# Transformer with a 32-expert mixture layer followed by two branched attention layers

A Trainium2 kernel in Tile, and a series of changes to it. Each change is traced through the code, then its result is given.

The kernel runs a recurrent and attention mixer, then a top-two mixture of 32 experts, then two layers with several attention branches. In the mixture part, `slots` turns the routing ranks into token lists of `CAP` = 64 rows per expert, and a Python loop unrolled over 16 expert pairs gathers rows of `u2_d` into `xgs`, transposes them on TensorE, multiplies by the streamed weights and adds the placed results to `h1`. `more` handles tokens beyond the first 64 of an expert with four nested `tc.If` blocks (64, 192, 320, 448), each holding a `tc.For_i` over the experts. Most SBUF tiles come from tags with a fixed number of slots in `NB`, and PSUM tiles from the tags `mm`, `tr` and `po`. Tile derives the waits between engines and DMAs from the accesses to each tile, and a slot is reused once its earlier tile has had its last access.

## The inputs

The reference program's inputs, by name, type and shape:

~~~text
x: float32 [1, 512, 1024]
c: float32 [1, 1024]
w_mod: float32 [1, 1024, 6144]
b_mod: float32 [1, 6144]
norm1_g: float32 [1, 1024]
w_in: float32 [1, 1024, 6472]
conv_w: float32 [1, 4, 1280]
conv_b: float32 [1, 1280]
w_rg_a: float32 [1, 10, 128, 128]
b_rg_a: float32 [1, 1280]
w_rg_x: float32 [1, 10, 128, 128]
b_rg_x: float32 [1, 1280]
lru_lambda: float32 [1, 1280]
kv_norm_g: float32 [1, 256]
w_uk: float32 [1, 256, 8, 128]
w_uv: float32 [1, 256, 8, 128]
w_rnn_out: float32 [1, 1280, 1024]
w_att_out: float32 [1, 1024, 1024]
w_out: float32 [1, 1024, 1024]
norm2_g: float32 [1, 1024]
w_group: float32 [1, 1024, 4]
b_group: float32 [1, 4]
w_expert: float32 [1, 1024, 32]
b_expert: float32 [1, 32]
moe_w1: float32 [1, 32, 1024, 512]
moe_w3: float32 [1, 32, 1024, 512]
moe_w2: float32 [1, 32, 512, 1024]
final_g: float32 [1024]
ln_in_g_2: float32 [1024]
ln_in_b_2: float32 [1024]
w_in_2: float32 [2, 1024, 6816]
b_gate_2: float32 [2, 3072]
na_rpb_2: float32 [2, 8, 15, 31]
diff_lambda_2: float32 [2, 4, 64]
diff_subln_g_2: float32 [2, 128]
mla_q_norm_g_2: float32 [2, 384]
mla_kv_norm_g_2: float32 [2, 256]
w_mla_qb_2: float32 [2, 384, 768]
w_mla_kvb_2: float32 [2, 256, 1024]
w_branch_2: float32 [2, 3, 512, 1024]
w_out_2: float32 [2, 1024, 1024]
ln1_g_2: float32 [2, 1024]
ln1_b_2: float32 [2, 1024]
w_ffn_in_2: float32 [2, 1024, 5632]
w_ffn_out_2: float32 [2, 2816, 1024]
ln2_g_2: float32 [2, 1024]
ln2_b_2: float32 [2, 1024]
~~~

## The kernel

This version passes the check below. Parts that the changes do not touch are left out, as marked.

~~~python
import math
from contextlib import ExitStack
import numpy as np
import concourse.bass as bass
import concourse.tile as tile
from concourse import mybir
from concourse.bass import ds
F32 = mybir.dt.float32
F32R = mybir.dt.float32r
BF16 = mybir.dt.bfloat16
I32 = mybir.dt.int32
AF = mybir.ActivationFunctionType
OP = mybir.AluOpType
AX = mybir.AxisListType.X
PSUM = bass.MemoryType.PSUM
DRAM = bass.MemoryType.DRAM
T = 512
D = 1024
NEG = -1e30
ALPHA = 4.0 ** 0.25
D_FF = 2816
SHIFT = 20.0
# ... lines 23 to 53 left out
def build(ctx, tc, I, out, dbg=None):
    nc = tc.nc
    V, S, G, PE = nc.vector, nc.scalar, nc.gpsimd, nc.tensor
    cp = ctx.enter_context(tc.tile_pool(name="cp", bufs=1))
    sb = ctx.enter_context(tc.tile_pool(name="sb", bufs=1))
    pp = ctx.enter_context(tc.tile_pool(name="pp", bufs=1, space=PSUM))
    dr = ctx.enter_context(tc.tile_pool(name="dr", bufs=1, space=DRAM))
    load = nc.sync.dma_start
    NB = dict(PG=24, PT=6, SG=5, SA=7, LO=4, RAW=3, WH=3, WL=3, SM=24)
    uid = [0]
    def t_(shape, dt, tag, name):
        uid[0] += 1
        return sb.tile(shape, dt, tag=tag, bufs=NB[tag], name=f"{name}_{uid[0]}")
    def pg(name, dt=F32R, shape=(128, 2, 512)):
        return t_(list(shape), dt, "PG", name)
    def pt_(name, dt=F32R, shape=(128, 2, 512)):
        return t_(list(shape), dt, "PT", name)
# ... lines 71 to 94 left out
    def sg(name, w=512, dt=F32):
        return t_([128, w], dt, "SG", name)
    def sa(name, w=512, dt=F32):
        return t_([128, w], dt, "SA", name)
    def sm(name, w, dt=F32):
        return t_([128, w], dt, "SM", name)
    def mmp(name, tag="mm"):
        uid[0] += 1
        return pp.tile([128, 512], F32, tag=tag, bufs=dict(mm=4, tr=3, po=1)[tag], name=f"{name}_{uid[0]}")
    def trp(name):
        return mmp(name, "tr")
    def const(name, shape, dt=F32):
        return cp.tile(list(shape), dt, name=name)
    def f(ap):
        return ap.bitcast(F32)
    def split(hi, lo, src, eng=None):
        S.copy(hi, src)
        (eng or V).tensor_tensor(lo, src, f(hi), OP.subtract)
    def split_sb(hi, lo, src):
        V.tensor_copy(hi, src)
        V.tensor_tensor(lo, src, f(hi), OP.subtract)
# ... lines 116 to 170 left out
    def bn_part(src, st=None, j=0, k=1):
        if st is None:
            st = sm("bst", 6 * k)
        V.bn_stats(st[:, 6 * j:6 * j + 6], src)
        return st
    def bn_done(st):
        mv = sm("bmv", 2)
        V.bn_aggr(mv, st.rearrange("p (a b) -> p a b", b=6))
        return mv
    def bn(src, n):
        k = -(-n // 512)
        st = None
        for j in range(k):
            st = bn_part(src[:, j * 512:min(n, j * 512 + 512)], st, j, k)
        return bn_done(st)
    def rms_stat(src, n, eps):
        return rms_of(bn(src, n), eps)
    def rms_of(mv, eps):
        v = sm("msq", 1)
        V.scalar_tensor_tensor(v, mv[:, 0:1], mv[:, 0:1], mv[:, 1:2], OP.mult, OP.add)
        V.tensor_scalar(v, v, eps, None, OP.add)
        return rsqrt(v, 1)
    def ln_stat(mv, v):
        r = rsqrt(v, 1)
        nm = sm("bnm", 1)
        V.scalar_tensor_tensor(nm, mv[:, 0:1], -1.0, r, OP.mult, OP.mult)
        return r, nm
    def transposed(tiles, name, evac):
        w = tiles[0].shape[1]
        for k in range(w // 128):
            b = trp(f"{name}{k}")
            for i in range(4):
                PE.transpose(b[:, i * 128:(i + 1) * 128], tiles[i][:, k * 128:(k + 1) * 128], ident)
            evac(k, b)
# ... lines 205 to 226 left out
    def mm3(ps, l, r, start, stop):
        mmk(ps, [(l, r)], start, stop)
    def mmk(ps, pairs, start, stop):
        for n, (l, r) in enumerate(pairs):
            PE.matmul(ps, l[0], r[1], start=start and n == 0, stop=False)
            PE.matmul(ps, l[1], r[0], start=False, stop=False)
        for n, (l, r) in enumerate(pairs):
            PE.matmul(ps, l[0], r[0], start=False, stop=stop and n == len(pairs) - 1)
    def stacked_k(src, name, view=lambda t: t):
        p = pg(name)
        for m in range(2):
            own, other = slice(64 * m, 64 * m + 64), slice(64 - 64 * m, 128 - 64 * m)
            S.copy(view(p[own, m]), src[own])
            V.tensor_tensor(view(p[other, m]), src[own], f(view(p[own, m])), OP.subtract)
        return p
# ... lines 242 to 251 left out
    def mm_stacked(ps, q, k, m, cols):
        PE.matmul(ps, q[1][:, m, cols], k, start=True, stop=False)
        PE.matmul(ps, q[0][:, m, cols], k, start=False, stop=True)
    class FM:
        def __init__(self, W, xs, base, end, eng=None):
            self.eng = eng
            self.W, self.xs, self.base, self.end = W, xs, base, end
            self.kgs = groups(len(xs), 8)
            self.cur = -1
# ... lines 261 to 273 left out
        def early(self, cols, name="fm"):
# ... lines 275 to 284 left out
            return [ps for ps, _, _ in o]
        def tile(self, c0, w=128, name="fm"):
            o = self.fetch(c0)
            ps = mmp(name)
            kt = len(self.xs)
            for (k0, g), raw in zip(self.kgs, self.raws):
                hi = t_([128, g, w], F32R, "WH", "wh")
                lo = t_([128, g, w], F32R, "WL", "wl")
                split(hi, lo, raw[:, :, o:o + w], self.eng)
                xs = self.xs[k0:k0 + g]
                mmk(ps[0:w, :], [((hi[:, k], lo[:, k]), (x[:, 0], x[:, 1])) for k, x in enumerate(xs)],
                    k0 == 0, k0 + g == kt)
            return ps
    class TM:
# ... lines 299 to 308 left out
        def fetch(self, k0):
            n, g = self.n, self.size[k0]
            if k0 not in self.raw:
                self.raw[k0] = t_([128, g, n], F32, "RAW", "raw")
                load(self.raw[k0], self.W[k0 * 128:(k0 + g) * 128, self.c0:self.c0 + n].rearrange("(k p) n -> p k n", p=128))
            return self.raw[k0]
        def piece(self, p, page=None):
# ... lines 316 to 323 left out
            return k0 + k1, g1, hi, lo
        def prepare(self):
            if self.first is None:
                self.first = [self.piece(p) for p in self.pieces[:self.lead]]
            return self
        def run(self, xs, evac, nxt=None):
            n, kt = self.n, self.kt
            pss = [None] * 4
            def products(i, k, g, hi, lo):
                if pss[i] is None:
                    pss[i] = mmp(f"{self.name}{i}")
                tk = slice(i * 128, (i + 1) * 128)
                mmk(pss[i][:, 0:n], [((xs[k + m][:, 0, tk], xs[k + m][:, 1, tk]), (hi[:, m], lo[:, m])) for m in range(g)],
                    k == 0, k + g == kt)
            end = len(self.pieces) - self.tail
            self.prepare()
            if self.lead:
                for i in range(4):
# ... lines 342 to 357 left out
    def dense_tm_g(xs, W, c0, n, evac, name="tm", **k):
        yield from TM(len(xs), W, c0, n, name, **k).run(xs, evac)
    def lagging(gen, later, lag=1):
        for _ in gen:
            while len(later) > lag:
                later.pop(0)()
        while later:
            later.pop(0)()
    def dense_tm(*a, **k):
        for _ in dense_tm_g(*a, **k):
            pass
# ... lines 369 to 391 left out
    PLAN = [(1, 1, 1, 1), (0, 0, 0, 0), (1, 1, 0, 0), (1, 1, 1, 1)]
    def mod_weights(j):
        raws = []
        k0 = 0
        while k0 < 8:
            big = PLAN[j][k0 // 2]
            g = 4 if big else 2
            raw = t_([128, g, 2, 256], F32, "RAW" if big else "PT", "raw")
            for t in range(2):
                load(raw[:, :, t], w_mod[k0 * 128:(k0 + g) * 128, t * 1024 + j * 256:t * 1024 + (j + 1) * 256]
# ... lines 402 to 405 left out
    def index_weights(j):
        raw = pg("qiw", F32)
        load(raw, w_in[j * 256:(j + 1) * 256, 3840:4352].rearrange("(k p) n -> p k n", p=128))
        return raw
# ... lines 410 to 419 left out
    def modulated_input(j, acc):
        ps = trp("modc")
        for m in range(4):
            PE.matmul(ps[:, m:m + 1], acc[:, m * 128:(m + 1) * 128], ones[:, 0:1], start=True, stop=True)
        c2 = slice(2 * j, 2 * j + 2)
        V.tensor_tensor(modc[:, c2], ps[:, 0:2], col["b_mod"][:, c2], OP.add)
# ... lines 426 to 461 left out
    def ev_ckv(i, ps):
        r = rms_stat(ps, 256, 1e-6)
        c = sg("chat", 256)
        S.activation(c, ps, AF.Copy, scale=r)
        chat.append(c)
# ... lines 467 to 469 left out
    ps = fm.tile(4352, 72)
# ... lines 471 to 541 left out
    gate_d = dr.tile([16, 128, 512], F32, name="gate_d")
    gT = []
    def gate(d):
        pga = fma.tile(4424 + 128 * d)
        th = sg("ga")
        S.activation(th, pga, AF.Sigmoid)
        load(gate_d[d], th)
    def rg_first(b, keep):
# ... lines 550 to 555 left out
        ps = fmx.tile(128 * b)
# ... lines 557 to 564 left out
    def rg_gates(b, w2, xc, y, keep):
        wh, wl = w2[:, 0], w2[:, 1]
        pr = trp("rga")
        mm3(pr, (wh[:, 0], wl[:, 0]), (xc[:, 0], xc[:, 1]), True, True)
        pi = trp("rgx")
        mm3(pi, (wh[:, 1], wl[:, 1]), (xc[:, 0], xc[:, 1]), True, True)
        tx = pt_("tx", F32)
        t, gx = tx[:, 0], tx[:, 1]
# ... lines 573 to 595 left out
    def rg_last(b, a, u, gx, y):
# ... lines 597 to 602 left out
        ps = fmg.tile(1280 + 128 * b)
# ... lines 604 to 612 left out
    def rg_lru():
        prev = []
        for g in range(6):
            keep = []
            for n in range(2):
                if g < 5:
# ... lines 619 to 621 left out
                    yield
                if prev:
                    rg_last(*prev[n])
                    yield
                if g < 5:
                    gates()
            if g < 5:
                prev = rg_decay(keep)
                yield
    def chain(*gs):
        for g in gs:
            yield from g
    weave((rg_lru(), 36), (chain(index_scores(), top_k(0, 8)), 50))
    A_d = dr.tile([8, 128, 512], F32, name="A_d")
    fmy = FM(I["w_rnn_out"][0], gT, 0, 1024)
    def branch_a():
        for d in range(8):
            th = sg("ga")
            load(th, gate_d[d])
            pya = fmy.tile(128 * d)
# ... lines 642 to 644 left out
    mod_d = dr.tile([4, 1024], F32, name="mod_d")
    def mod_rows(m0, m1):
        for m in range(m0, m1):
# ... lines 648 to 658 left out
            for hf in range(2):
# ... lines 660 to 662 left out
                ps = trp("mrow")
                PE.matmul(ps[0:1, :], ones[:, 0:1], a[:, cs], start=True, stop=True)
                V.tensor_tensor(br[0:1, :], br[0:1, :], ps[0:1, :], OP.add)
                if m == 2:
# ... lines 667 to 679 left out
    P_d = dr.tile([16 * 960], F32, name="P_d")
# ... lines 681 to 685 left out
    E_d = dr.tile([8, 16 * 512 + 64], F32, name="E_d")
# ... lines 687 to 692 left out
    Bd = dr.tile([16, 128, 512], F32, name="Bd")
# ... lines 694 to 698 left out
    for l in range(2):
        lv = sg("lv", 256)
        load(lv, I["diff_lambda_2"][l].rearrange("a b -> (a b)").partition_broadcast(128))
        lp = sg("lp", 128)
        lv4 = lv.rearrange("p (a t b) -> p a t b", a=2, t=2)
# ... lines 704 to 716 left out
    def queries(h):
        ps = fmq.tile(2560 + 128 * h)
        p = pg("qT")
        split(p[:, 0], p[:, 1], ps)
        qT[h] = p
    def gate_b():
        for d in range(10, 16):
            gate(d)
            yield
    att = []
    kv = {}
    def latent_kv(g):
        raw = t_([128, 2, 2, 256], F32, "RAW", "raw")
        for n, nm in enumerate(("w_uk", "w_uv")):
            load(raw[:, n], I[nm][0].rearrange("(k p) h d -> p k (h d)", p=128)[:, :, g * 256:g * 256 + 256])
# ... lines 732 to 735 left out
        for hh in range(2):
            ps = mmp("ak")
            ks = slice(hh * 128, (hh + 1) * 128)
            mmk(ps, [((hi[:, 0, k, ks], lo[:, 0, k, ks]), (cT[k][:, 0], cT[k][:, 1])) for k in range(2)], True, True)
            p = pg("kP")
            split(p[:, 0], p[:, 1], ps)
            kps.append(p)
        for u in range(2):
            ps = mmp("av")
            for m in range(2):
                tk = slice((2 * u + m) * 128, (2 * u + m + 1) * 128)
                mmk(ps[:, m * 256:(m + 1) * 256], [((cT[k][:, 0, tk], cT[k][:, 1, tk]), (hi[:, 1, k], lo[:, 1, k]))
                                                   for k in range(2)], True, True)
            p = pg("vP")
            split(p[:, 0], p[:, 1], ps)
# ... lines 751 to 753 left out
    def att_score(h, i):
# ... lines 755 to 763 left out
        ps = trp("as")
        tk = slice(i * 128, (i + 1) * 128)
        mm3(ps[:, 0:n], (q[:, 0, tk], q[:, 1, tk]), (kP[:, 0, 0:n], kP[:, 1, 0:n]), True, True)
        if i % 2 == 0:
            Pr["bm"] = t_([128, 2, 512], F32, "LO", "bm")
# ... lines 769 to 787 left out
    def att_products(h, j, pt):
        if j == 0:
            Pr["po"] = mmp("ao", "po")
        po, vP = Pr["po"], kv[h // 2][1]
        n = 512 - 128 * j
        hd = slice((h % 2) * 128, (h % 2) * 128 + 128)
        mm3(po[:, j * 128:512], (vP[j][:, 0, hd], vP[j][:, 1, hd]), (pt[:, 0, 0:n], pt[:, 1, 0:n]), j == 0, j == 3)
        if j == 3:
            p = pg("att")
            split(p[:, 0], p[:, 1], po)
            att.append(p)
    weave((pipelined(8, att_score, att_out), 36), (gate_b(), 6), (mod_rows(1, 4), 13))
    fmb = FM(I["w_att_out"][0], att, 0, 1024)
    mT = []
    for d in range(8):
        ps = fmb.tile(128 * d)
        a = sg("A")
        load(a, A_d[d])
        v = sg("mv")
        load(v, gate_d[8 + d])
        V.tensor_tensor(v, v, ps, OP.mult)
        G.tensor_tensor(v, v, a, OP.add)
        p = pg("mT")
        hi, lo = (p[:, n].rearrange("p (c r) -> p r c", r=8) for n in range(2))
        split(hi, lo, v.rearrange("p (r c) -> p r c", r=8))
        mT.append(p)
    def row(name, src, pinned=False):
        t = pg(name, F32, (128, 1024))
        ins = load(t, src.partition_broadcast(128))
        if pinned:
            tc.keep_in_program_order(ins)
        return t
    g1R = row("g1R", mod_d[0])
    carved = [None, 1024]
    def carve(name, shape, dt=F32):
        n = int(np.prod(shape[1:]))
        if carved[1] + n > 1024:
            carved[0], carved[1] = carve_pages.pop(0), 0
        a = carved[0][:, carved[1]:carved[1] + n]
        carved[1] += n
        if len(shape) == 3:
            a = a.rearrange("p (a b) -> p a b", b=shape[2])
        elif len(shape) == 4:
            a = a.rearrange("p (a b c) -> p a b c", b=shape[2], c=shape[3])
        return a if dt == F32 else a.bitcast(dt)
    carve_pages = [pg("carve", F32, (128, 1024))]
    for p in carve_pages:
        G.memset(p[:, 0:1], 0.0)
    h1, h1t = [], []
    xv = I["x"][0].rearrange("(r c) d -> c r d", r=8)
    for i in range(4):
        x = t_([128, 2, 512], F32, "LO", "h1")
# ... lines 840 to 853 left out
    V.memset(oneb, 1.0)
    sh2R = row("sh2R", mod_d[1])
    sc2R = row("sc2R", mod_d[2])
    u2_d = dr.tile([512, 1024], F32, name="u2_d")
    wge = t_([128, 8, 36], F32, "SG", "wge")
# ... lines 859 to 882 left out
    def modulated(i):
        r = rms_of(bn_done(sts[i]), 1e-6)
        u = hss[i]
        for hf in range(2):
            cs = slice(hf * 512, hf * 512 + 512)
            V.scalar_tensor_tensor(u[:, cs], u[:, cs], r, sh2R[:, cs], OP.mult, OP.add)
        later.append(lambda: logits(i, u))
    def logits(i, u):
# ... lines 891 to 893 left out
        for q in range(2):
# ... lines 895 to 899 left out
            for k in range(4):
                cs = slice(k * 128, k * 128 + 128)
                ks.append(((wgh[:, 4 * q + k], wgl[:, 4 * q + k]), (p[:, 0, cs], p[:, 1, cs])))
        mmk(lg[0:36, i * 128:(i + 1) * 128], ks, True, True)
    for hf in range(2):
        lagging(dense_tm_g(mT, I["w_out"][0], hf * 512, 512, ev_mix(hf), "mix", tail=3 * hf), later, 2)
# ... lines 906 to 914 left out
    def bc(ap, n):
        return ap.unsqueeze(2).to_broadcast([128, 4, n])
    def br(ap, n):
        return ap.unsqueeze(1).to_broadcast([128, 4, n])
# ... lines 919 to 948 left out
    V.tensor_reduce(cnt, ps[:, 128:160], AX, OP.max)
    cnti = const("cnti", [128, 1], I32)
    V.tensor_copy(cnti, cnt)
    rank = const("rank", [128, 4, 2])
    rt = sg("rt", 256).rearrange("p (i j n) -> p i j n", i=4, j=2)
# ... lines 954 to 959 left out
    CAP = 64
    slot_tiles = [(const(f"tok{n}", [128, w], I32), const(f"ids{n}", [128, w], I32), const(f"gts{n}", [128, w]))
                  for n, w in enumerate((16, 32))]
    def halves(dst, src, paired):
        if not paired:
            return [(dst, src)]
        s2 = src.rearrange("p (j t) -> p t j", t=2)
        return [(dst[0:CAP], s2[0:CAP, 0]), (dst[CAP:128], s2[CAP:128, 1])]
    def slots(tiles, base, paired):
        tok, ids, gt = tiles
        rb = rank
        if base:
            rb = sg("rb", 8).rearrange("p (i j) -> p i j", j=2)
            V.tensor_scalar(rb, rank, -float(base), None, OP.add)
        R = pt_("R", F32R, (128, 8, 128))
        n = CAP if paired else 128
        for o in range(0, 128, n):
            V.tensor_tensor(R[:, :, o:o + n], iota[:, 0:n].unsqueeze(1).to_broadcast([128, 8, n]),
                            rb.rearrange("p i j -> p (i j)").unsqueeze(2).to_broadcast([128, 8, n]), OP.is_equal)
        ps = trp("slots")
        for m in range(8):
            PE.matmul(ps[:, 0:32], R[:, m], pay[:, m // 2, m % 2], start=m == 0, stop=m == 7)
        a = ps[:, 0:32]
        z = sg("sz", 32)
        V.tensor_scalar(z, a, 0.0, 1000000.0, OP.is_equal, OP.mult)
        V.scalar_tensor_tensor(z, z, -1.0, a, OP.add, OP.add)
        for d, s in halves(ids, z, paired):
            V.tensor_copy(d, s)
        V.tensor_scalar(tok, ids, 1, None, OP.logical_shift_right)
        def gates():
            ps = trp("slotg")
            for m in range(8):
                PE.matmul(ps[:, 0:64], R[:, m], payg[:, m // 2, m % 2], start=m == 0, stop=m == 7)
            a = sg("sg", 64)
            V.tensor_copy(a, ps[:, 0:64])
            V.tensor_tensor(a[:, 0:32], a[:, 0:32], a[:, 32:64], OP.add)
            for d, s in halves(gt, a[:, 0:32], paired):
                V.tensor_copy(d, s)
        return tok, ids, gt, gates
    tok0, ids0, gt0, gates0 = slots(slot_tiles[0], 0, True)
    ge = carve("ge", [128, 4, 4])
    V.tensor_tensor(ge, gl, bc(gm, 4), OP.subtract)
    S.activation(ge, ge, AF.Sigmoid, bias=shiftc)
    gw = carve("gw", [128, 4])
    V.tensor_reduce(gw, ge, AX, OP.add)
    gt = carve("gt", [128, 4, 4])
    V.tensor_tensor(gt, ge, goh, OP.mult)
    gs = carve("gs", [128, 4])
    V.tensor_reduce(gs, gt, AX, OP.add)
    V.reciprocal(gw, gw)
    V.tensor_tensor(gw, gw, gs, OP.mult)
    gate = carve("gate", [128, 4, 2])
    ex = carve("ex", [128, 4])
    V.tensor_tensor(ex, m1, m2, OP.subtract)
    for j in range(2):
        S.activation(gate[:, :, j], ex, AF.Sigmoid, scale=1.0 - 2 * j)
        V.tensor_tensor(gate[:, :, j], gate[:, :, j], gw, OP.mult)
    gth = const("gth", [128, 4, 2], F32R)
    gtl = const("gtl", [128, 4, 2], F32R)
    split_sb(gth, gtl, gate)
    for j in range(2):
        for n, val in enumerate((gth, gtl)):
            V.tensor_tensor(payg[:, :, j, 32 * n:32 * n + 32], oh[:, :, j], bc(f(val)[:, :, j], 32), OP.mult)
    gates0()
    def normalizer(gcol, bcol, gvec, bvec, dst):
        gR = row("lng", gvec, True)
        bR = row("lnb", bvec, True)
        pages = []
        def norm(i, v, mv, var, later=None):
            r, nm = ln_stat(mv, var)
            if gcol is None:
                eng = V if i == 3 else G
                for cs in (slice(0, 512), slice(512, 1024)):
                    S.activation(v[:, cs], v[:, cs], AF.Identity, bias=nm, scale=r)
                    eng.tensor_tensor(v[:, cs], v[:, cs], gR[:, cs], OP.mult)
                    eng.tensor_tensor(v[:, cs], v[:, cs], bR[:, cs], OP.add)
                    load(dst(i)[:, :, cs], v[:, cs])
                return
            S.activation(v, v, AF.Identity, bias=nm, scale=r)
            if later is None:
                turn(i, v)
            else:
                later.append(lambda: turn(i, v))
        def turn(i, v):
            if not pages:
                pages.extend(pg("xT") for _ in range(8))
            tk = slice(i * 128, (i + 1) * 128)
            for q in range(2):
                b = trp("xt")
                s = sg("xs")
                for k in range(4):
                    PE.transpose(b[:, k * 128:(k + 1) * 128], v[:, (4 * q + k) * 128:(4 * q + k + 1) * 128], ident)
                for k in range(4):
                    kk, c = 4 * q + k, slice(k * 128, k * 128 + 128)
                    S.activation(s[:, c], b[:, c], AF.Identity, bias=bcol[:, kk:kk + 1], scale=gcol[:, kk:kk + 1])
                    split(pages[kk][:, 0, tk], pages[kk][:, 1, tk], s[:, c])
            G.tensor_tensor(v, v, gR, OP.mult)
            G.tensor_tensor(v, v, bR, OP.add)
            load(dst(i), v)
        return norm, pages
    def with_eps(mv, eps):
        v = sm("bvr", 1)
        V.tensor_scalar(v, mv[:, 1:2], eps, None, OP.add)
        return v
    def rows_of(t):
        return lambda i: t[i * 128:(i + 1) * 128, :]
    NG = 2
    xgs = [pg("xg", F32, (128, 1024)) for _ in range(NG)]
    for x in xgs:
        G.memset(x, 0.0)
    def gather(tokc, xg):
        G.indirect_dma_start(out=xg, out_offset=None, in_=u2_d[:, :],
                             in_offset=bass.IndirectOffsetOnAxis(ap=tokc, axis=0), bounds_check=511, oob_is_err=False)
    def hidden(p1, p3):
        hd = sg("hid")
        S.activation(hd, p1, AF.Tanh, scale=0.5)
        V.scalar_tensor_tensor(hd, hd, 1.0, p1, OP.add, OP.mult)
        V.scalar_tensor_tensor(hd, hd, 0.5, p3, OP.mult, OP.mult)
        return hd
    def token_rows(tok, out):
        V.tensor_copy(out[:, 0], tok)
        for i in range(1, 4):
            V.tensor_scalar(out[:, i], out[:, 0], -128.0 * i, None, OP.add)
    def outputs(py, gtc, rows):
        place = sa("place", 512, F32R)
        V.tensor_tensor(place.rearrange("p (i n) -> p i n", n=128), iota[:, 0:128].unsqueeze(1).to_broadcast([128, 4, 128]),
                        rows.unsqueeze(2).to_broadcast([128, 4, 128]), OP.is_equal)
        y = pt_("y", F32, (128, 1024))
        yh = pt_("yh", F32R, (128, 1024))
        yl = pt_("yl", F32R, (128, 1024))
        for m in range(2):
            cs = slice(m * 512, m * 512 + 512)
            V.scalar_tensor_tensor(y[:, cs], py[m], gtc, g2R[:, cs], OP.mult, OP.mult)
            split(yh[:, cs], yl[:, cs], y[:, cs])
        def combine():
            for i in range(4):
                for m in range(2):
                    cs = slice(m * 512, m * 512 + 512)
                    ps = trp("cmb")
                    pl = place[:, i * 128:(i + 1) * 128]
                    PE.matmul(ps, pl, yl[:, cs], start=True, stop=False)
                    PE.matmul(ps, pl, yh[:, cs], start=False, stop=True)
                    V.tensor_tensor(h1[i][m], h1[i][m], ps, OP.add)
                    yield
        return combine()
    def tokens(tokc, xg):
        gather(tokc, xg)
        xh = pt_("xh", F32R, (128, 8, 128))
        xl = pt_("xl", F32R, (128, 8, 128))
        for q in range(2):
            b = trp("xgt")
            for k in range(4):
                PE.transpose(b[:, k * 128:(k + 1) * 128], xg[:, (4 * q + k) * 128:(4 * q + k + 1) * 128], ident)
            split(xh[:, 4 * q:4 * q + 4], xl[:, 4 * q:4 * q + 4], b.rearrange("p (k n) -> p k n", n=128))
        return xh, xl
    def expert_in(W1, W3, xh, xl):
        pss = []
        for W in (W1, W3):
            ps = mmp("e1")
            for q in range(4):
                raw = t_([128, 2, 512], F32, "RAW", "w13")
                load(raw, W[q * 256:(q + 1) * 256, :].rearrange("(k p) n -> p k n", p=128))
                hi = t_([128, 2, 512], F32R, "WH", "wh")
                lo = t_([128, 2, 512], F32R, "WL", "wl")
                split(hi, lo, raw)
                mmk(ps, [((xh[:, 2 * q + k], xl[:, 2 * q + k]), (hi[:, k], lo[:, k])) for k in range(2)],
                    q == 0, q == 3)
            pss.append(ps)
        return hidden(*pss)
    def expert_out(hd, W2):
        b = trp("hdt")
        for k in range(4):
            PE.transpose(b[:, k * 128:(k + 1) * 128], hd[:, k * 128:(k + 1) * 128], ident)
        hp = pt_("hp")
        split(hp[:, 0], hp[:, 1], b)
        py = [mmp("e2") for _ in range(2)]
        for k in range(4):
            raw = t_([128, 1024], F32, "RAW", "w2r")
            load(raw, W2[k * 128:(k + 1) * 128, :])
            hi = t_([128, 1024], F32R, "WH", "wh")
            lo = t_([128, 1024], F32R, "WL", "wl")
            split(hi, lo, raw)
            for m in range(2):
                cs = slice(m * 512, m * 512 + 512)
                ks = slice(k * 128, k * 128 + 128)
                mm3(py[m], (hp[:, 0, ks], hp[:, 1, ks]), (hi[:, cs], lo[:, cs]), k == 0, k == 3)
        return py
    def pair_gather(j):
        gather(tok0[:, j:j + 1], xgs[j % NG])
    def pair_tokens(j):
        xg = xgs[j % NG]
        xT = pt_("xx", F32, (128, 8, 128))
        cols = xg.rearrange("p (a j) -> p j a", j=8)
        for q in range(2):
            b = trp("xgt")
            for k in range(4):
                PE.transpose(b[:, k * 128:(k + 1) * 128], cols[:, 4 * q + k], ident)
            (V.tensor_copy if q else S.copy)(xT[:, 4 * q:4 * q + 4].rearrange("p k n -> p (k n)"), b)
        return xT
    def both(ps, lhs, rhs, start, stop):
        for h in range(2):
            hs = slice(CAP * h, CAP * h + CAP)
            PE.matmul(ps[hs], lhs[:, hs], rhs[h], start=start, stop=stop)
    def pair_in(j, xT, beside):
        pss = []
        for nm in ("moe_w1", "moe_w3"):
            W = [I[nm][0, 2 * j + h].rearrange("(p a) n -> p a n", a=8) for h in range(2)]
            ps = mmp("e1")
            for q in range(4):
                ws = []
                for h in range(2):
                    raw = t_([128, 2, 512], F32, ("PG", "PG", "WH", "WL")[q], "w13")
                    load(raw, W[h][:, 2 * q:2 * q + 2])
                    ws.append(raw)
                for k in range(2):
                    both(ps, xT[:, 2 * q + k], [w[:, k] for w in ws], q + k == 0, q + k == 4)
                next(beside, None)
            pss.append(ps)
        return hidden(*pss)
    def pair_loads(j):
        W = [I["moe_w2"][0, 2 * j + h].rearrange("(p a) n -> p a n", a=4) for h in range(2)]
        ws = []
        for k in range(4):
            for h in range(2):
                raw = pg("w2r", F32, (128, 1024))
                load(raw, W[h][:, k])
                ws.append(raw)
        return ws
    def pair_out(j, hd, ws):
        b = trp("hdt")
        cols = hd.rearrange("p (a j) -> p j a", j=4)
        for k in range(4):
            PE.transpose(b[:, k * 128:(k + 1) * 128], cols[:, k], ident)
        hp = sg("hp")
        S.copy(hp, b)
        py = [mmp("e2") for _ in range(2)]
        for k in range(4):
            for m in range(2):
                cs = slice(m * 512, m * 512 + 512)
                both(py[m], hp[:, k * 128:k * 128 + 128], [w[:, cs] for w in ws[2 * k:2 * k + 2]], k == 0, k == 3)
        return outputs(py, gt0[:, j:j + 1], rows0[:, :, j])
    def nav_weights(l):
        return TM(8, I["w_in_2"][l], 1024, 512, "nav", lead=3)
    g2R = row("g2R", mod_d[3])
    xres = [dr.tile([512, 1024], F32, name=f"xres{n}") for n in range(4)]
    most = nc.values_load(cnti[0:1, 0:1], min_val=0, max_val=512,
                          skip_runtime_bounds_check_because="a count of at most 512 tokens")
    def more(base):
        with tc.If(most > base):
            tok, ids, gt, gates = slots(slot_tiles[1], base, False)
            gates()
            with tc.For_i(0, 32, 1) as e:
                tk = sm("tkc", 1, I32)
                V.tensor_copy(tk, tok[:, ds(e, 1)])
                gc = sm("gtc", 1)
                V.tensor_copy(gc, gt[:, ds(e, 1)])
                rows = sm("tkr", 4).rearrange("p (i n) -> p i n", n=1)
                token_rows(tk, rows)
                def w(nm):
                    return I[nm][0, ds(e, 1)].rearrange("o k n -> (o k) n")
                hd = expert_in(w("moe_w1"), w("moe_w3"), *tokens(tk, xgs[1]))
                for _ in outputs(expert_out(hd, w("moe_w2")), gc, rows[:, :, 0]):
                    pass
            if base + 128 < T:
                more(base + 128)
    rows0 = const("rows0", [128, 4, 16])
    token_rows(tok0, rows0)
    nav_tm = None
    beside = iter(())
    prev = None
    pair_gather(0)
    more(CAP)
    pair_gather(1)
    xs = pair_tokens(0)
    for j in range(17):
        hd = None
        if j < 16:
            hd = pair_in(j, xs, beside)
        if j < 15:
            xs = pair_tokens(j + 1)
        if j < 14:
            pair_gather(j + 2)
        if j == 16:
            fgR = row("fgR", I["final_g"])
            nav_tm = nav_weights(0).prepare()
        if prev is not None:
            for _ in beside:
                pass
            beside = pair_out(j - 1, prev, pair_loads(j - 1))
        prev = hd
    for _ in beside:
        pass
    def softmax_row(ps, scale, dst, n=512):
        mx = sm("mx", 1)
        V.tensor_reduce(mx, ps, AX, OP.max)
        V.tensor_scalar(mx, mx, -scale, -SHIFT, OP.mult, OP.add)
        su = sm("su", 1)
        S.activation(dst, ps, AF.Sigmoid, bias=mx, scale=scale, accum_out=su)
        V.reciprocal(su, su)
        return su
    def p_transposed(Ps, j, name):
        b = trp(name)
        for i in range(4):
            PE.transpose(b[:, i * 128:(i + 1) * 128], Ps[i][:, j * 128:(j + 1) * 128], ident)
        p = pt_("pt")
        split(p[:, 0], p[:, 1], b)
        return p
    def rope_rows(t, sl, half, tab, nh, i0, ni):
        x1 = t[:, :, :, sl:sl + half]
        x2 = t[:, :, :, sl + half:sl + 2 * half]
        cs = tab[:, 0, i0:i0 + ni].unsqueeze(2).to_broadcast([128, ni, nh, half])
        sn = tab[:, 1, i0:i0 + ni].unsqueeze(2).to_broadcast([128, ni, nh, half])
        w = ni * nh * half
        tmp = [sg(f"rp{k}", w).rearrange("p (i h d) -> p i h d", i=ni, h=nh) for k in range(2)]
# ... lines 1274 to 1279 left out
    def layer(l, xT, nav_tm, x_in, x_mid, x_out):
        w_in2 = I["w_in_2"][l]
        m_d = dr.tile([8, 128, 512], F32, name=f"m_d{l}")
        t_d = dr.tile([24, 128, 512], F32, name=f"t_d{l}")
# ... lines 1284 to 1286 left out
        def na_qk(j):
            ps = fq.tile(128 * j)
            naq.append(stacked_q(ps, "naq"))
            ps = fk.tile(512 + 128 * j)
            nak.append(stacked_k(ps.rearrange("p (c r) -> p c r", r=8), "nak", lambda t: t.rearrange("p (r c) -> p c r", c=64)))
        nav = {}
        def ev_nav(i, ps):
            p = pg("nav")
            split(p[:, 0], p[:, 1], ps)
            nav[i * 128] = p
        for _ in nav_tm.run(xT, ev_nav):
            pass
        for o in (64, 192, 320):
# ... lines 1300 to 1305 left out
        def na_score(u, _):
# ... lines 1307 to 1318 left out
            for m in range(2):
                n = 2 * n2 + m
                ks = min(max(16 * n - 8, 0), 32)
                tk = slice(n * 128, n * 128 + 128)
                mm_stacked(ps3[:, m], q, kv[:, :, ks:ks + 32], h % 2, tk)
                off = (16, 8, 8, 0)[n]
                bv = bt.rearrange("p (r c) -> p r c", c=64)[:, :, off:off + 32]
# ... lines 1326 to 1335 left out
            P = sa("naP")
# ... lines 1337 to 1347 left out
        def na_products(u, pt):
# ... lines 1349 to 1353 left out
            for m in range(2):
                n = 2 * n2 + m
                ks = min(max(16 * n - 8, 0), 32) * 8
                mmk(po[0:64, n * 128:(n + 1) * 128],
                    [((nav[ks + 128 * c][:, 0, hc], nav[ks + 128 * c][:, 1, hc]),
                      (pt[:, 0, (2 * m + c) * 128:(2 * m + c + 1) * 128],
                       pt[:, 1, (2 * m + c) * 128:(2 * m + c + 1) * 128])) for c in range(2)], True, True)
            if n2:
                if h % 2 == 0:
                    nP["of"] = sa("naof")
                of = nP["of"]
                S.copy(of[64 * (h % 2):64 * (h % 2) + 64], po[0:64])
                if h % 2:
                    p = pg("na_out")
                    split_sb(p[:, 0], p[:, 1], of)
                    na_out.append(p)
        fgs = [FM(w_in2, xT, 3744 + 1024 * b, 3744 + 1024 * (b + 1)) for b in range(3)]
        def gate(b, d):
            ps = fgs[b].tile(3744 + 1024 * b + 128 * d)
            th = sg("bg")
            c = l * 24 + b * 8 + d
            S.activation(th, ps, AF.Sigmoid, bias=col["b_gate"][:, c:c + 1])
            return th
        def gates(b, dst, ds_=range(8)):
            for d in ds_:
                load(t_d[dst + d], gate(b, d))
                yield
        def branch(b, xs, src, mT=None):
            fb = FM(I["w_branch_2"][l, b], xs, 0, 1024)
            for d in range(8):
                th = sg("tl")
                load(th, t_d[src + d])
                pb = fb.tile(128 * d)
# ... lines 1387 to 1404 left out
                def ev_df(i, ps, t4=t4):
                    S.copy(t4[i], ps)
# ... lines 1407 to 1410 left out
                def ev_t(k, b, pages=pages, nm=nm):
                    pages.append(stacked_q(b, nm) if nm == "dfq" else stacked_k(b, nm))
# ... lines 1413 to 1415 left out
            def ev_dv(i, ps):
                p = pg("dfv")
                split(p[:, 0], p[:, 1], ps)
                dfv.append(p)
# ... lines 1420 to 1423 left out
        def df_score(h, i):
            q, kk = qk[0][h], qk[1][h]
            tk = slice(i * 128, (i + 1) * 128)
            if i % 2 == 0:
                dP[h, i // 2] = pt_("dfP", F32)
            es = []
            for m in range(2):
                ps = trp("dfs")
                mm_stacked(ps, q, kk[:, m], m, tk)
                e = sa("dfe") if m else dP[h, i // 2][:, i % 2]
                su = softmax_row(ps, 0.125, e)
# ... lines 1435 to 1439 left out
        def df_av(h, j):
            pt = p_transposed([dP[h, i // 2][:, i % 2] for i in range(4)], j, "dfpt")
            return lambda: df_products(h, j, pt)
# ... lines 1443 to 1454 left out
        def df_norm(o, sq):
            pm = trp("dfm")
            PE.matmul(pm, ones, sq, start=True, stop=True)
            V.tensor_scalar(sq, pm, 1.0 / 128, 1e-6, OP.mult, OP.add)
            y = sa("dfr")
# ... lines 1460 to 1470 left out
            def ev_cq(i, ps):
                r = rms_stat(ps, 384, 1e-6)
                c = sg("cq", 384)
                S.activation(c, ps, AF.Copy, scale=r)
                chat.append(c)
# ... lines 1476 to 1483 left out
            def ev_ckv(i, ps):
                r = rms_stat(ps[:, 0:256], 256, 1e-6)
                c = sg("ckv", 256)
                S.activation(c, ps[:, 0:256], AF.Copy, scale=r)
                chat2.append(c)
                S.copy(krt[:, i * 32:(i + 1) * 32], ps[:, 256:288])
# ... lines 1490 to 1503 left out
        def mla_kv():
# ... lines 1505 to 1507 left out
            for tt in (1, 0):
                raw = t_([128, 2, 8, 64], F32, "RAW", "raw")
                for k in range(2):
                    load(raw[:, k], wkv[:, k, tt])
# ... lines 1512 to 1514 left out
                for i in range(4):
                    ps = mmp("mkv")
                    tk = slice(i * 128, (i + 1) * 128)
                    for k in range(2):
                        if tt:
                            mm3(ps, (ckT[k][:, 0, tk], ckT[k][:, 1, tk]), (hi[:, k], lo[:, k]), k == 0, k == 1)
                        else:
                            mm3(ps, (hi[:, k, tk], lo[:, k, tk]), (ckT[k][:, 0], ckT[k][:, 1]), k == 0, k == 1)
                    if tt:
                        p = pg("mv", shape=(128, 8, 2, 64))
# ... lines 1525 to 1534 left out
            def ev_qb(i, ps):
                S.copy(qb[i], ps)
# ... lines 1537 to 1554 left out
        def mla_score(h, i):
# ... lines 1556 to 1559 left out
            q, kk = mP["qk", h]
            tk = slice(i * 128, (i + 1) * 128)
            ps = mmp("ms")
            mm3(ps, (q[0:96, 0, tk], q[0:96, 1, tk]), (kk[0:96, 0], kk[0:96, 1]), True, True)
            if i % 2 == 0:
                mP["e"] = t_([128, 2, 512], F32, "LO", "me")
# ... lines 1566 to 1572 left out
        def mla_av(h, j):
            pt = p_transposed([mP[h, i] for i in range(4)], j, "mpt")
            return lambda: mla_products(h, j, pt)
        def mla_products(h, j, pt):
# ... lines 1577 to 1579 left out
            def small():
                PE.matmul(po[0:64], mv[j][:, h, 0], pt[:, 1], start=False, stop=False)
            if j:
                small()
# ... lines 1584 to 1586 left out
            if j == 3:
                if h % 2 == 0:
                    mP["of"] = sa("mof")
                of = mP["of"]
                of = of[64 * (h % 2):64 * (h % 2) + 64]
                S.copy(of, po[64:128])
                V.tensor_tensor(of, po[0:64], of, OP.add)
                of = mP["of"]
                if h % 2:
                    p = pg("mla_out")
                    split_sb(p[:, 0], p[:, 1], of)
                    mla_out.append(p)
        mT = []
# ... lines 1600 to 1632 left out
        for j in range(22):
            pgt = first.pop(0) if j < 2 else fgt.tile(128 * j)
# ... lines 1635 to 1637 left out
            pup = first.pop(0) if j < 1 else fup.tile(D_FF + 128 * j)
# ... lines 1639 to 1643 left out
        if l == 0:
            return xT, residual(hid, I["w_ffn_out_2"][l], x_mid, "ffo", norm, nxt=lambda: nav_weights(1))
        residual(hid, I["w_ffn_out_2"][l], x_mid, "ffo", norm)
    lat0 = {}
    norm, xT = normalizer(col["ln_in_g"], col["ln_in_b"], I["ln_in_g_2"], I["ln_in_b_2"], rows_of(xres[0]))
    for i in range(4):
# ... lines 1650 to 1652 left out
        S.activation(sq, a, AF.Square, accum_out=ms)
        V.tensor_tensor(a, a, fgR, OP.mult)
        mv = bn(a, 1024)
        v = sm("msq", 1)
        V.tensor_scalar(v, ms, 1e-5 / 1024, 1e-11, OP.mult, OP.add)
        V.tensor_tensor(v, v, mv[:, 1:2], OP.add)
        norm(i, a, mv, v)
    xT, nav_tm = layer(0, xT, nav_tm, xres[0], xres[1], rows_of(xres[2]))
    o4 = out.rearrange("o (r c) d -> c (o r) d", r=8)
    layer(1, xT, nav_tm, xres[2], xres[3], lambda i: o4[16 * i:16 * i + 16])
_NAMES = ['x', 'c', 'w_mod', 'b_mod', 'norm1_g', 'w_in', 'conv_w', 'conv_b', 'w_rg_a', 'b_rg_a', 'w_rg_x', 'b_rg_x',
          'lru_lambda', 'kv_norm_g', 'w_uk', 'w_uv', 'w_rnn_out', 'w_att_out', 'w_out', 'norm2_g', 'w_group', 'b_group',
          'w_expert', 'b_expert', 'moe_w1', 'moe_w3', 'moe_w2', 'final_g', 'ln_in_g_2', 'ln_in_b_2', 'w_in_2', 'b_gate_2',
          'na_rpb_2', 'diff_lambda_2', 'diff_subln_g_2', 'mla_q_norm_g_2', 'mla_kv_norm_g_2', 'w_mla_qb_2',
          'w_mla_kvb_2', 'w_branch_2', 'w_out_2', 'ln1_g_2', 'ln1_b_2', 'w_ffn_in_2', 'w_ffn_out_2', 'ln2_g_2', 'ln2_b_2']
def kernel(**inputs):
    import concourse.bacc as _bacc
    from concourse.bass_utils import run_bass_kernel_spmd as _run
    nc = _bacc.Bacc("TRN2", target_bir_lowering=False, num_devices=1, dynamic_dma_scratch_size=4096)
    arrays, aps = {}, {}
    def add(key, a):
        a = np.ascontiguousarray(a)
        arrays[f"in_{key}_dram"] = a
        aps[key] = nc.dram_tensor(f"in_{key}_dram", a.shape, mybir.dt.from_np(a.dtype), kind="ExternalInput").ap()
# ... lines 1677 to 1680 left out
    out = nc.dram_tensor("out_0_dram", (1, T, D), F32, kind="ExternalOutput").ap()
    with tile.TileContext(nc) as tc, ExitStack() as ctx:
        build(ctx, tc, aps, out)
    r = _run(nc, [arrays], core_ids=[0])
    return r.results[0]["out_0_dram"]
~~~

## The check

Each version is built for the chip and then run in the instruction-level simulator with its race detector on. The run must end, and the outputs must be finite and agree with the reference within bounds. A version can fail by a data race (a PSUM bank conflict among them), a semaphore race, a deadlock, NaN or inf, wrong values, a read of memory that it has not written, or a refusal by the build. The simulator fills memory that was never written with NaN and refuses most reads of bytes that still belong to an earlier tile. Tile gives a tile its slot at its first write; tiles of one tag take their slots in the order in which the code first writes them, while other ready work may be reordered; a deadlock over slots is found when the kernel is built.

## Change 1, to the kernel above

~~~diff
--- before.py
+++ after.py
@@ -811,11 +811,9 @@
         hi, lo = (p[:, n].rearrange("p (c r) -> p r c", r=8) for n in range(2))
         split(hi, lo, v.rearrange("p (r c) -> p r c", r=8))
         mT.append(p)
-    def row(name, src, pinned=False):
+    def row(name, src):
         t = pg(name, F32, (128, 1024))
-        ins = load(t, src.partition_broadcast(128))
-        if pinned:
-            tc.keep_in_program_order(ins)
+        load(t, src.partition_broadcast(128))
         return t
     g1R = row("g1R", mod_d[0])
     carved = [None, 1024]
@@ -1022,8 +1020,8 @@
             V.tensor_tensor(payg[:, :, j, 32 * n:32 * n + 32], oh[:, :, j], bc(f(val)[:, :, j], 32), OP.mult)
     gates0()
     def normalizer(gcol, bcol, gvec, bvec, dst):
-        gR = row("lng", gvec, True)
-        bR = row("lnb", bvec, True)
+        gR = row("lng", gvec)
+        bR = row("lnb", bvec)
         pages = []
         def norm(i, v, mv, var, later=None):
             r, nm = ln_stat(mv, var)
@@ -1144,10 +1142,9 @@
                 ks = slice(k * 128, k * 128 + 128)
                 mm3(py[m], (hp[:, 0, ks], hp[:, 1, ks]), (hi[:, cs], lo[:, cs]), k == 0, k == 3)
         return py
-    def pair_gather(j):
-        gather(tok0[:, j:j + 1], xgs[j % NG])
     def pair_tokens(j):
         xg = xgs[j % NG]
+        gather(tok0[:, j:j + 1], xg)
         xT = pt_("xx", F32, (128, 8, 128))
         cols = xg.rearrange("p (a j) -> p j a", j=8)
         for q in range(2):
@@ -1227,9 +1224,6 @@
     nav_tm = None
     beside = iter(())
     prev = None
-    pair_gather(0)
-    more(CAP)
-    pair_gather(1)
     xs = pair_tokens(0)
     for j in range(17):
         hd = None
@@ -1237,18 +1231,19 @@
             hd = pair_in(j, xs, beside)
         if j < 15:
             xs = pair_tokens(j + 1)
-        if j < 14:
-            pair_gather(j + 2)
-        if j == 16:
-            fgR = row("fgR", I["final_g"])
-            nav_tm = nav_weights(0).prepare()
         if prev is not None:
             for _ in beside:
                 pass
-            beside = pair_out(j - 1, prev, pair_loads(j - 1))
+            ws = pair_loads(j - 1)
+            if j == 16:
+                fgR = row("fgR", I["final_g"])
+            beside = pair_out(j - 1, prev, ws)
         prev = hd
     for _ in beside:
         pass
+    more(CAP)
+    nav_tm = nav_weights(0)
+    nav_tm.prepare()
     def softmax_row(ps, scale, dst, n=512):
         mx = sm("mx", 1)
         V.tensor_reduce(mx, ps, AX, OP.max)
~~~

The change gathers each pair's rows inside `pair_tokens`, moves `more(CAP)` and the `nav_weights(0)` preparation after the pair loop, loads `fgR` after the last `pair_loads`, and drops the pinning of `lng` and `lnb`. Two things are to be checked: whether every `PG` tile finds a slot in code order with `xgs` live until `more`, and whether `most` still holds the count at each `tc.If`.

`NB` gives `PG` 24 slots. The carve page, the two `xgs` and `g2R` take four, which leaves 20. One pass of the loop claims eight `w13` in `pair_in` (two weights, `q` 0 and 1, two halves) and eight `w2r` in `pair_loads`, 16 together. Each is read by the `both` calls that follow it, so its slot comes back without any later `PG` tile. `fgR` is one more after the last eight. `lng` and `lnb` follow in tag order, and no earlier tile's release depends on them. The body of `more` wants every slot of `PT`, `SG`, `RAW`, `WH` and `WL`. The draining of `beside` stands before it, so the last reads of the loop's tiles in these tags are issued, and `nav_weights(0)` comes after the block. Every tile finds a slot.

`V.tensor_copy(cnti, cnt)` writes the count before `nc.values_load` reads it. The pair loop is plain Python, unrolled into straight code. `more` reads the same `most` at 64, 192, 320 and 448, the inner three after a `tc.For_i` that counts in its own `e`. The value is the loaded count at each of the four.

Verdict: it passes the check.

Result: the version passed the check.

## Change 2, on top of change 1

~~~diff
--- before.py
+++ after.py
@@ -811,9 +811,11 @@
         hi, lo = (p[:, n].rearrange("p (c r) -> p r c", r=8) for n in range(2))
         split(hi, lo, v.rearrange("p (r c) -> p r c", r=8))
         mT.append(p)
-    def row(name, src):
+    def row(name, src, pinned=False):
         t = pg(name, F32, (128, 1024))
-        load(t, src.partition_broadcast(128))
+        ins = load(t, src.partition_broadcast(128))
+        if pinned:
+            tc.keep_in_program_order(ins)
         return t
     g1R = row("g1R", mod_d[0])
     carved = [None, 1024]
@@ -1199,8 +1201,7 @@
         return TM(8, I["w_in_2"][l], 1024, 512, "nav", lead=3)
     g2R = row("g2R", mod_d[3])
     xres = [dr.tile([512, 1024], F32, name=f"xres{n}") for n in range(4)]
-    most = nc.values_load(cnti[0:1, 0:1], min_val=0, max_val=512,
-                          skip_runtime_bounds_check_because="a count of at most 512 tokens")
+    most = None
     def more(base):
         with tc.If(most > base):
             tok, ids, gt, gates = slots(slot_tiles[1], base, False)
@@ -1214,7 +1215,7 @@
                 token_rows(tk, rows)
                 def w(nm):
                     return I[nm][0, ds(e, 1)].rearrange("o k n -> (o k) n")
-                hd = expert_in(w("moe_w1"), w("moe_w3"), *tokens(tk, xgs[1]))
+                hd = expert_in(w("moe_w1"), w("moe_w3"), *tokens(tk, xgs[0]))
                 for _ in outputs(expert_out(hd, w("moe_w2")), gc, rows[:, :, 0]):
                     pass
             if base + 128 < T:
@@ -1241,6 +1242,8 @@
         prev = hd
     for _ in beside:
         pass
+    most = nc.values_load(cnti[0:1, 0:1], min_val=0, max_val=512,
+                          skip_runtime_bounds_check_because="a count of at most 512 tokens")
     more(CAP)
     nav_tm = nav_weights(0)
     nav_tm.prepare()
~~~

The change loads `most` from `cnti` just before `more(CAP)` instead of before the pair loop, lets `more` gather into `xgs[0]`, and restores an optional `pinned` argument of `row`. Two things are to be checked: whether `more` sees the loaded `most` rather than `None` at each `tc.If`, and whether the gathers into `xgs[0]` come after the pair loop's last read of it.

`more` is a closure inside `build`, and `tc.If(most > base)` looks `most` up when the function is called. `most = None` stands above the definition, the `nc.values_load` of `cnti` stands directly above `more(CAP)`, and that is the only outer call. The inner calls `more(base + 128)` run inside it, for 192, 320 and 448. All four comparisons therefore use the loaded value.

`pair_tokens(j)` uses `xgs[j % NG]` with `NG = 2`, and `j` reaches 15. The last pair on `xgs[0]` is 14, whose eight transposes are written before the loop ends. The gathers of `more` come after them in the code and write the same tile, so Tile makes them wait for those reads. Empty slots carry a token number above 511; their rows keep finite data and match no column of `place`.

`row` gets `pinned` back with default `False`, and both calls in `normalizer` pass two arguments, so its loads are as in the version it starts from. At the block, `beside` is drained and `nav_weights(0)` is still to come, so the loop and the preparation leave the block its `PT` and `RAW` slots.

Verdict: it passes the check.

Result: the version passed the check.

## Change 3, to the kernel above

~~~diff
--- before.py
+++ after.py
@@ -1227,9 +1227,6 @@
     nav_tm = None
     beside = iter(())
     prev = None
-    pair_gather(0)
-    more(CAP)
-    pair_gather(1)
     xs = pair_tokens(0)
     for j in range(17):
         hd = None
~~~

The change deletes the calls `pair_gather(0)`, `more(CAP)` and `pair_gather(1)` that stand before the pair loop. Two things are to be checked: whether `xgs[0]` and `xgs[1]` hold the gathered rows of pairs 0 and 1 when `pair_tokens` reads them, and whether every token beyond an expert's first `CAP` slots has its contribution added to `h1`.

`G.memset(x, 0.0)` fills both `xgs`, and the rows of a pair arrive only through `pair_gather`. After the deletion the one call left is `pair_gather(j + 2)` under `if j < 14`, which serves pairs 2 to 15. `xs = pair_tokens(0)` runs before the loop and transposes `xgs[0]`. At `j` = 0, `pair_tokens(1)` transposes `xgs[1]`, and only then does `pair_gather(2)` write `xgs[0]`. Pairs 0 and 1 therefore read zeros.

Zero rows give zero `p1` and `p3`, and `hidden` multiplies by both, so `hd` is 0, `py` is 0, and `combine` adds 0 to `h1`. Every token routed to experts 0 to 3 loses that expert's share. The memset makes the data finite, so nothing but the numbers shows it.

`more(CAP)` was the single outer call of `more`, so an expert's tokens from rank 64 upwards are also never added. That second loss needs a count above 64, while the first strikes any token of the first four experts, and strikes in the first pairs. The output departs from the reference.

Verdict: it gives wrong values.

Result: the version gave wrong values.

~~~text
output 0 (1, 512, 1024): relative error 1.201e+00 (under 2e-2 is asked for); farthest at (0, 138, 373): 3.5449001789093018 for -2.743577718734741
~~~

## Change 4, to the kernel above

~~~diff
--- before.py
+++ after.py
@@ -1134,7 +1134,7 @@
         split(hp[:, 0], hp[:, 1], b)
         py = [mmp("e2") for _ in range(2)]
         for k in range(4):
-            raw = t_([128, 1024], F32, "RAW", "w2r")
+            raw = pg("w2r", F32, (128, 1024))
             load(raw, W2[k * 128:(k + 1) * 128, :])
             hi = t_([128, 1024], F32R, "WH", "wh")
             lo = t_([128, 1024], F32R, "WL", "wl")
~~~

The change takes the `w2r` weight tile of `expert_out` from tag `PG` instead of tag `RAW`. Two things are to be checked: whether `PG` has a slot for each `w2r` inside the `tc.For_i` body without waiting on a tile released only after it, and whether the pair loop's later `PG` tiles take slots only after `w2r` has been read.

`expert_out` claims four `w2r` per `tc.For_i` body, and `more` nests four levels (64, 192, 320, 448), so the outer `tc.If` holds 16 `PG` tiles. The block is scheduled as one unit, so these slots must be free when it starts. Live around it are the two `xgs`, `g2R` and, counted in full, the one carve page: four of 24. That leaves 20 for 16. A `w2r` of [128, 1024] F32 is 4 KiB per partition, the size of the usual (128, 2, 512) page. Its last reads are the two instructions of `split(hi, lo, raw)` in the same body, so no `w2r` waits on a tile outside.

The pair loop's `w13` and `w2r` come after `more(CAP)` in the code, and tiles of a tag are first written in code order. Nothing from outside is placed between the block's instructions either. A page of the loop therefore takes a slot only behind the block, and Tile makes its load wait for the `split` that read the slot's earlier tile. `w13` of `expert_in` still uses `RAW`, now with less demand on three slots.

Verdict: it passes the check.

Result: the version passed the check.

## Change 5, on top of change 1

~~~diff
--- before.py
+++ after.py
@@ -1199,8 +1199,7 @@
         return TM(8, I["w_in_2"][l], 1024, 512, "nav", lead=3)
     g2R = row("g2R", mod_d[3])
     xres = [dr.tile([512, 1024], F32, name=f"xres{n}") for n in range(4)]
-    most = nc.values_load(cnti[0:1, 0:1], min_val=0, max_val=512,
-                          skip_runtime_bounds_check_because="a count of at most 512 tokens")
+    most = None
     def more(base):
         with tc.If(most > base):
             tok, ids, gt, gates = slots(slot_tiles[1], base, False)
@@ -1214,7 +1213,7 @@
                 token_rows(tk, rows)
                 def w(nm):
                     return I[nm][0, ds(e, 1)].rearrange("o k n -> (o k) n")
-                hd = expert_in(w("moe_w1"), w("moe_w3"), *tokens(tk, xgs[1]))
+                hd = expert_in(w("moe_w1"), w("moe_w3"), *tokens(tk, xgs[0]))
                 for _ in outputs(expert_out(hd, w("moe_w2")), gc, rows[:, :, 0]):
                     pass
             if base + 128 < T:
@@ -1241,6 +1240,8 @@
         prev = hd
     for _ in beside:
         pass
+    most = nc.values_load(cnti[0:1, 0:1], min_val=0, max_val=512,
+                          skip_runtime_bounds_check_because="a count of at most 512 tokens")
     more(CAP)
     nav_tm = nav_weights(0)
     nav_tm.prepare()
~~~

The change loads `most` from `cnti` after the pair loop instead of before it, and lets `more` gather into `xgs[0]` instead of `xgs[1]`. Two things are to be checked: whether `more` sees the loaded `most` rather than `None` at each `tc.If`, and whether the gathers into `xgs[0]` come after the last transpose that reads it in `pair_tokens`.

`most` is a local of `build` that `more` captures by name; `tc.If(most > base)` evaluates it at the call. The order in the code is `most = None`, the definition of `more`, the pair loop, `nc.values_load`, then `more(CAP)`. The levels 192, 320 and 448 are calls made from inside that one. Each `tc.If` compares the loaded count, and `cnti` was complete before the pair loop.

`xgs[0]` serves the even pairs, the last being 14: `pair_tokens(14)` is issued at `j` = 13 and reads the tile in eight transposes. `pair_tokens(15)` uses `xgs[1]`. The gather in `tokens` writes `xgs[0]` later in the code, and Tile orders a write behind earlier reads of the same tile. Rows that the gather leaves alone, because their token number exceeds 511, hold finite data from an earlier gather or the memset, and `place` has no 1 for them.

The block also finds its slots. `for _ in beside: pass` has issued the last reads of `yh`, `yl` and `place`, the loop's weights lie in `PG`, `WH` and `WL`, and `nav_weights(0)` comes after.

Verdict: it passes the check.

Result: the version passed the check.

## Change 6, to the kernel above

~~~diff
--- before.py
+++ after.py
@@ -1022,8 +1022,8 @@
             V.tensor_tensor(payg[:, :, j, 32 * n:32 * n + 32], oh[:, :, j], bc(f(val)[:, :, j], 32), OP.mult)
     gates0()
     def normalizer(gcol, bcol, gvec, bvec, dst):
-        gR = row("lng", gvec, True)
-        bR = row("lnb", bvec, True)
+        gR = row("lng", gvec)
+        bR = row("lnb", bvec)
         pages = []
         def norm(i, v, mv, var, later=None):
             r, nm = ln_stat(mv, var)
@@ -1117,7 +1117,7 @@
         for W in (W1, W3):
             ps = mmp("e1")
             for q in range(4):
-                raw = t_([128, 2, 512], F32, "RAW", "w13")
+                raw = pg("w13", F32)
                 load(raw, W[q * 256:(q + 1) * 256, :].rearrange("(k p) n -> p k n", p=128))
                 hi = t_([128, 2, 512], F32R, "WH", "wh")
                 lo = t_([128, 2, 512], F32R, "WL", "wl")
~~~

The change takes the `w13` weight tile of `expert_in` from tag `PG` instead of `RAW` and no longer pins the loads of `lng` and `lnb`. Two things are to be checked: whether `PG` has slots for `w13` inside the `tc.For_i` body while the tiles live around it keep theirs, and whether the unpinned loads of `gR` and `bR` can take their slots without a circular wait.

`expert_in` claims one `w13` for each of two weights and four `q`, eight per body. `more` nests four levels, so the outer `tc.If` contains 32 of them, more than the 24 slots of `PG`. The block is scheduled as one unit, and it can start only when `PG` has slots for what its body uses; with 32 tiles that is the whole tag. In the unchanged kernel the same demand falls on `RAW`, where no tile lives across the block.

`PG` has such tiles. Both `xgs` are memset before the block and read by `pair_tokens` after it, and `g2R` is read by `outputs` inside the block and in every later pair. With these three and the carve page, four slots are held and 20 are free. The block does not use `xgs[0]` and waits for its slot; that is released after the last pair that reads it; the pairs stand behind the block, which gathers into `xgs[1]` and adds to `h1` first. The circle closes at the first `w13`.

The unpinned `gR` and `bR` play no part: in tag order they stand behind the pair loop's tiles, so they hold no slot here.

Verdict: it deadlocks.

Result: the version deadlocked.

~~~text
DeadlockException: Deadlock detected!
Tile w13_1074_5723 (needed by I-5650, BassTileConditionalBlock from kernel.py::1208) is waiting for a slot of tag 'PG' of pool 'sb' (bufs=24); only 4 of that tag's slots are held (by carve_960_4968, g2R_1059_5629, xg_1057_5625, xg_1058_5626), but this control-flow block can't start until as many are free as its body uses.
If the tiles on a line above must be live at the same time, raise bufs= for their tag or give some of them another tag.
  line 1682, in kernel: with tile.TileContext(nc) as tc, ExitStack() as ctx:
~~~

## Change 7, on top of change 5

~~~diff
--- before.py
+++ after.py
@@ -1115,7 +1115,7 @@
         for W in (W1, W3):
             ps = mmp("e1")
             for q in range(4):
-                raw = t_([128, 2, 512], F32, "RAW", "w13")
+                raw = pg("w13", F32)
                 load(raw, W[q * 256:(q + 1) * 256, :].rearrange("(k p) n -> p k n", p=128))
                 hi = t_([128, 2, 512], F32R, "WH", "wh")
                 lo = t_([128, 2, 512], F32R, "WL", "wl")
@@ -1132,7 +1132,7 @@
         split(hp[:, 0], hp[:, 1], b)
         py = [mmp("e2") for _ in range(2)]
         for k in range(4):
-            raw = t_([128, 1024], F32, "RAW", "w2r")
+            raw = pg("w2r", F32, (128, 1024))
             load(raw, W2[k * 128:(k + 1) * 128, :])
             hi = t_([128, 1024], F32R, "WH", "wh")
             lo = t_([128, 1024], F32R, "WL", "wl")
@@ -1199,7 +1199,8 @@
         return TM(8, I["w_in_2"][l], 1024, 512, "nav", lead=3)
     g2R = row("g2R", mod_d[3])
     xres = [dr.tile([512, 1024], F32, name=f"xres{n}") for n in range(4)]
-    most = None
+    most = nc.values_load(cnti[0:1, 0:1], min_val=0, max_val=512,
+                          skip_runtime_bounds_check_because="a count of at most 512 tokens")
     def more(base):
         with tc.If(most > base):
             tok, ids, gt, gates = slots(slot_tiles[1], base, False)
@@ -1236,15 +1237,13 @@
             ws = pair_loads(j - 1)
             if j == 16:
                 fgR = row("fgR", I["final_g"])
+                more(CAP)
+                nav_tm = nav_weights(0)
             beside = pair_out(j - 1, prev, ws)
         prev = hd
+    nav_tm.prepare()
     for _ in beside:
         pass
-    most = nc.values_load(cnti[0:1, 0:1], min_val=0, max_val=512,
-                          skip_runtime_bounds_check_because="a count of at most 512 tokens")
-    more(CAP)
-    nav_tm = nav_weights(0)
-    nav_tm.prepare()
     def softmax_row(ps, scale, dst, n=512):
         mx = sm("mx", 1)
         V.tensor_reduce(mx, ps, AX, OP.max)
~~~

The change takes the weight tiles of `expert_in` and `expert_out` from `PG`, loads `most` before the pair loop, calls `more(CAP)` before the last `pair_out`, and prepares `nav_tm` before draining `beside`. Two things are to be checked: whether `PG` has slots for `more` while the last `ws` tiles wait, and whether `prepare` gets its slots with `combine` of the last pair still pending.

Each level of `more` now claims eight `w13` and four `w2r` from `PG`, 48 over four levels, so the block wants all 24 slots. Held at that point are the last eight `ws`, `xgs[0]`, `g2R`, `fgR` and the carve page. The `ws` are read only by `pair_out`, written below `more(CAP)`. That demand cannot be met, but the body meets another one earlier.

Its first tile is `rb = sg("rb", 8)` in `slots`. A level uses four `SG` tiles, `rb`, `sz`, `sg` and `hid`, 16 in all against five slots, so a block scheduled as one unit wants the whole tag. `prev`, the `hid` of pair 15, holds one `SG` slot. Its readers are the transposes in `pair_out`, into `trp("hdt")`; tag `tr` is first written in code order, so that tile stands behind the block's `tr` tiles. The block waits for the slot of `hid`, `hid` waits for `pair_out`, `pair_out` waits for the block.

`prepare` and the pending `combine` do not compete: `prepare` claims `WH` and `WL`, `combine` claims `tr`. Their order does not open the circle.

Verdict: it deadlocks.

Result: the version deadlocked.

~~~text
DeadlockException: Deadlock detected!
Tile raw_2154_9905 (needed by I-9906, InstDMACopy from kernel.py::271) is waiting for a slot of tag 'RAW' of pool 'sb' (bufs=3); all of that tag's slots are held by raw_2053_9401, raw_2054_9403, raw_2148_9864.
Tile rb_1781_8302 (needed by I-8301, BassTileConditionalBlock from kernel.py::1205) is waiting for a slot of tag 'SG' of pool 'sb' (bufs=5); only 1 of that tag's slots is held (by hid_1747_8195), but this control-flow block can't start until as many are free as its body uses.
If the tiles on a line above must be live at the same time, raise bufs= for their tag or give some of them another tag.
  line 1677, in kernel: with tile.TileContext(nc) as tc, ExitStack() as ctx:
~~~

## Change 8, on top of change 5

~~~diff
--- before.py
+++ after.py
@@ -1199,7 +1199,8 @@
         return TM(8, I["w_in_2"][l], 1024, 512, "nav", lead=3)
     g2R = row("g2R", mod_d[3])
     xres = [dr.tile([512, 1024], F32, name=f"xres{n}") for n in range(4)]
-    most = None
+    most = nc.values_load(cnti[0:1, 0:1], min_val=0, max_val=512,
+                          skip_runtime_bounds_check_because="a count of at most 512 tokens")
     def more(base):
         with tc.If(most > base):
             tok, ids, gt, gates = slots(slot_tiles[1], base, False)
@@ -1236,15 +1237,14 @@
             ws = pair_loads(j - 1)
             if j == 16:
                 fgR = row("fgR", I["final_g"])
+                nav_tm = nav_weights(0)
             beside = pair_out(j - 1, prev, ws)
+            if j == 16:
+                more(CAP)
         prev = hd
+    nav_tm.prepare()
     for _ in beside:
         pass
-    most = nc.values_load(cnti[0:1, 0:1], min_val=0, max_val=512,
-                          skip_runtime_bounds_check_because="a count of at most 512 tokens")
-    more(CAP)
-    nav_tm = nav_weights(0)
-    nav_tm.prepare()
     def softmax_row(ps, scale, dst, n=512):
         mx = sm("mx", 1)
         V.tensor_reduce(mx, ps, AX, OP.max)
~~~

The change loads `most` before the pair loop, constructs `nav_tm` before the last `pair_out`, calls `more(CAP)` right after it, and runs `prepare` before draining `beside`. Two things are to be checked: whether `more` gets its `PT` slots while `yh` and `yl` of the last pair wait for `combine`, and whether any `RAW` tile claimed at `nav_tm`'s construction leaves `more` the slots it needs.

`pair_out(15, ...)` runs `outputs`, which writes `place`, `y`, `yh` and `yl` and returns `combine()`, a generator that has not started. The readers of `yh` and `yl` are the `cmb` matmuls in `combine`, and these are written only by `for _ in beside: pass`, below `more(CAP)` and `prepare`. Two of the six `PT` slots are held.

A level of `more` uses seven `PT` tiles: `R`, `xh`, `xl`, `hp`, `y`, `yh`, `yl`. Four levels make 28, and the `tc.If` is scheduled as one unit, so it wants all six slots and finds four. `R` is the first of them. The two missing slots need the `cmb` matmuls; their PSUM tiles have tag `tr`, first written in code order, behind the block's own `slots`, `xgt`, `hdt` and `cmb`. Their adds to `h1` also follow the block's adds. The block waits for `yh` and `yl`, they wait for `combine`, and `combine` waits for the block.

The body's first `RAW` tile is `w13`, written after `R`. Whatever the construction of `nav_tm` holds, the block has already stopped at `PT`.

Verdict: it deadlocks.

Result: the version deadlocked.

~~~text
DeadlockException: Deadlock detected!
Tile R_1792_8344 (needed by I-8341, BassTileConditionalBlock from kernel.py::1205) is waiting for a slot of tag 'PT' of pool 'sb' (bufs=6); only 2 of that tag's slots are held (by yh_1789_8333, yl_1790_8334), but this control-flow block can't start until as many are free as its body uses.
If the tiles on a line above must be live at the same time, raise bufs= for their tag or give some of them another tag.
  line 1678, in kernel: with tile.TileContext(nc) as tc, ExitStack() as ctx:
~~~
